# A change to a kernel

A Trainium2 kernel in Tile for eight cores. Each change is traced through the code before it is run; then its result is given, and at the end why.

## The inputs

From the reference program:

~~~python
D_MODEL = 2048
BATCH = 1
SEQ = 512
DEPTH = 1
D_CONV = D_MODEL // 2
CONV_WIDTH = 31
D_POOL = D_MODEL // 2
POOL_WINDOWS = (2, 4, 8, 16)
N_POOL_GROUPS = len(POOL_WINDOWS)
POOL_GROUP_DIM = D_POOL // N_POOL_GROUPS
N_BRANCHES = 2
D_IN_PROJ = 2 * D_CONV + D_POOL + N_BRANCHES * D_MODEL
D_FF = 5632
FFN_CONV_WIDTH = 3
PLE_DIM = 256
EPS = 1e-6
kernel_name = "hybrid_conformer_pool_gated_block"
_drawn_inputs = setup_float32
def setup_float32(seed: int = 0) -> dict:
    key = jax.random.key(0)
    ks = jax.random.split(key, 32)
    nrm = lambda k, shape, scale: jax.random.normal(k, shape, jnp.float32) * scale
    gain = lambda k, n: 1.0 + 0.01 * jax.random.normal(k, (n,), jnp.float32)
    return {
        "x": nrm(ks[0], (BATCH, SEQ, D_MODEL), 1.0),
        "p": nrm(ks[1], (DEPTH, BATCH, SEQ, PLE_DIM), 1.0),
        "mix_pre_g": gain(ks[2], D_MODEL),
        "w_in": nrm(ks[3], (D_MODEL, D_IN_PROJ), D_MODEL ** -0.5),
        "conv_a_w": nrm(ks[4], (CONV_WIDTH, D_CONV), CONV_WIDTH ** -0.5),
        "conv_a_b": nrm(ks[5], (D_CONV,), 0.01),
        "ln_a_g": gain(ks[6], D_CONV),
        "ln_a_b": nrm(ks[7], (D_CONV,), 0.01),
        "w_a_out": nrm(ks[8], (D_CONV, D_MODEL), D_CONV ** -0.5),
        "pool_w": nrm(ks[9], (N_POOL_GROUPS, POOL_GROUP_DIM, POOL_GROUP_DIM), POOL_GROUP_DIM ** -0.5),
        "pool_scale": 1.0 + 0.1 * jax.random.normal(ks[10], (D_POOL,), jnp.float32),
        "w_b_out": nrm(ks[11], (D_POOL, D_MODEL), D_POOL ** -0.5),
        "w_o": nrm(ks[12], (D_MODEL, D_MODEL), D_MODEL ** -0.5),
        "mix_post_g": gain(ks[13], D_MODEL),
        "ffn_pre_g": gain(ks[14], D_MODEL),
        "w_up": nrm(ks[15], (D_MODEL, 2 * D_FF), D_MODEL ** -0.5),
        "conv_f_w": nrm(ks[16], (FFN_CONV_WIDTH, 2 * D_FF), FFN_CONV_WIDTH ** -0.5),
        "conv_f_b": nrm(ks[17], (2 * D_FF,), 0.01),
        "w_down": nrm(ks[18], (D_FF, D_MODEL), D_FF ** -0.5),
        "ffn_post_g": gain(ks[19], D_MODEL),
        "w_ple": nrm(ks[20], (PLE_DIM, D_MODEL), PLE_DIM ** -0.5),
        "w_ple_gate": nrm(ks[21], (D_MODEL, D_MODEL), D_MODEL ** -0.5),
        "ple_post_g": gain(ks[22], D_MODEL),
    }
def setup_float32(seed=0):
    import zlib
    import numpy as np
    out = dict(_drawn_inputs(seed))
    spreads = {}
    factors = {'mix_pre_g': 6.708,
     'conv_a_b': 23.226,
     'ln_a_g': 46.657,
     'ln_a_b': 49.544,
     'mix_post_g': 30.668,
     'ffn_pre_g': 36.441,
     'conv_f_b': 37.076,
     'ffn_post_g': 173.955,
     'ple_post_g': 200.0}
    for name, (base, spread) in spreads.items():
        noise = np.random.default_rng([zlib.crc32(name.encode()), seed]).standard_normal(out[name].shape)
        drawn = base * np.exp(spread * noise) if base else spread * noise
        out[name] = __import__('jax').numpy.asarray(drawn.astype(out[name].dtype))
    for name, factor in factors.items():
        out[name] = (out[name] * factor).astype(out[name].dtype)
    return out
def setup_inputs():
    return {k: jnp.asarray(v).astype(jnp.bfloat16) for k, v in setup_float32(0).items()}
~~~

## The kernel

This version passes the check below.

~~~python
from concourse import bass, mybir
from concourse.masks import make_identity
G8 = [list(range(8))]
BF = mybir.dt.bfloat16
F32 = mybir.dt.float32
F16 = mybir.dt.float16
I32 = mybir.dt.int32
ALU = mybir.AluOpType
AF = mybir.ActivationFunctionType
AX = mybir.AxisListType
EPS = 1e-6
KB = 1024
ALL = ("core_a", "core_b", "hbm")
def input_shard_spec():
    return {
        "conv_a_w": (None, ALL),
        "conv_a_b": (ALL,),
        "ln_a_g": (ALL,),
        "ln_a_b": (ALL,),
        "w_a_out": (None, ALL),
        "w_b_out": (None, ALL),
        "w_o": (ALL, None),
        "w_down": (ALL, None),
    }
def kernel(tc, ins, outs):
    nc = tc.nc
    out = outs[0][0]
    x = ins["x"][0]
    pin = ins["p"][0, 0]
    ds = bass.ds
    pid = nc.sync.partition_id()
    pid_v = nc.vector.partition_id()
    from contextlib import ExitStack
    es = ExitStack()
    cst = es.enter_context(tc.sbuf_pool(name="cst", bufs=1))
    ar = es.enter_context(tc.sbuf_pool(name="arena", bufs=1))
    agp = es.enter_context(tc.sbuf_pool(name="agp", bufs=1))
    wk = es.enter_context(tc.sbuf_pool(name="wk", bufs=2))
    psm = es.enter_context(tc.psum_pool(name="psm", bufs=5))
    pst = es.enter_context(tc.psum_pool(name="pst", bufs=2))
    pss = es.enter_context(tc.psum_pool(name="pss", bufs=1))
    def at(name, shape, off, dt=BF, **kw):
        return ar.tile(shape, dt, name=name, offset=int(off * KB), **kw)
    xt = at("xt", [128, 4, 2048], 0)
    hT = at("hT", [128, 16, 512], 16, F16)
    win_ag = at("win_ag", [128, 16, 128], 32)
    win_av = at("win_av", [128, 16, 128], 36)
    win_b = at("win_b", [128, 16, 128], 40)
    win_ga = at("win_ga", [128, 16, 256], 44)
    win_gb = at("win_gb", [128, 16, 256], 52)
    diag = at("diag", [128, 31, 128], 60)
    poolw = at("poolw", [128, 8, 256], 68)
    wb = at("wb", [128, 8, 256], 72)
    pwT = at("pwT", [128, 8, 256], 76)
    wa = at("wa", [128, 8, 256], 124)
    Wp = at("Wp", [128, 8, 256], 128)
    wo = at("wo", [128, 2, 2048], 132)
    sgt = at("sgt", [128, 4, 512], 140, F16)
    for m in range(4):
        nc.sync.dma_start(out=xt[:, m, :], in_=x[m * 128:(m + 1) * 128, :])
    w_in = ins["w_in"]
    def win_load(t, base, wd):
        nc.sync.dma_start(out=t[:], in_=w_in[:, ds(pid * wd + base, wd)].rearrange("(j p) c -> p j c", p=128))
    prmA = cst.tile([16, 128], BF, name="prmA")
    prmB = cst.tile([102, 128], BF, name="prmB")
    nc.scalar.dma_start(out=prmA[:], in_=ins["mix_pre_g"].rearrange("(r c) -> r c", c=128))
    win_load(win_ag, 1024, 128)
    win_load(win_av, 0, 128)
    win_load(win_b, 2048, 128)
    nc.scalar.dma_start(out=prmB[0:16, :], in_=ins["ffn_pre_g"].rearrange("(r c) -> r c", c=128))
    nc.scalar.dma_start(out=prmB[16:47, :], in_=ins["conv_a_w"][:, :])
    nc.scalar.dma_start(out=prmB[47:48, :], in_=ins["ln_a_g"][:].unsqueeze(0))
    nc.scalar.dma_start(out=prmB[48:49, :], in_=ins["ln_a_b"][:].unsqueeze(0))
    nc.scalar.dma_start(out=prmB[49:57, :], in_=ins["pool_scale"].rearrange("(r c) -> r c", c=128))
    cab = cst.tile([128, 128], BF, name="cab")
    nc.scalar.dma_start(out=cab[:], in_=ins["conv_a_b"][:].partition_broadcast(128))
    win_load(win_ga, 3072, 256)
    win_load(win_gb, 5120, 256)
    cfw = ins["conv_f_w"]
    cfb = ins["conv_f_b"]
    for k in range(3):
        for s in range(2):
            nc.sync.dma_start(
                out=prmB[57 + k * 10 + s * 5:57 + k * 10 + s * 5 + 5, :],
                in_=cfw[k, ds(pid * 704 + s * 5632, 640)].rearrange("(r c) -> r c", c=128))
            nc.sync.dma_start(
                out=prmB[97 + k:98 + k, s * 64:(s + 1) * 64],
                in_=cfw[k, ds(pid * 704 + (s * 5632 + 640), 64)].unsqueeze(0))
    for s in range(2):
        nc.sync.dma_start(
            out=prmB[87 + s * 5:92 + s * 5, :],
            in_=cfb[ds(pid * 704 + s * 5632, 640)].rearrange("(r c) -> r c", c=128))
        nc.sync.dma_start(
            out=prmB[100:101, s * 64:(s + 1) * 64],
            in_=cfb[ds(pid * 704 + (s * 5632 + 640), 64)].unsqueeze(0))
    nc.sync.dma_start(out=poolw[:], in_=ins["pool_w"].rearrange("g (h p) d -> p (g h) d", p=128))
    nc.sync.dma_start(out=wb[:], in_=ins["w_b_out"].rearrange("(j p) c -> p j c", p=128))
    nc.sync.dma_start(out=wa[:], in_=ins["w_a_out"].rearrange("(j p) c -> p j c", p=128))
    nc.sync.dma_start(out=wo[:], in_=ins["w_o"].rearrange("(j p) c -> p j c", p=128))
    xo, pot, gb_ = [], [], []
    for h in range(2):
        t = cst.tile([128, 512], BF, name=f"xo{h}")
        for q in range(4):
            nc.sync.dma_start(out=t[q * 32:(q + 1) * 32, :], in_=x[ds(pid * 32 + h * 256, 32), q * 512:(q + 1) * 512])
        xo.append(t)
        t = cst.tile([32, 256], BF, name=f"po{h}")
        nc.sync.dma_start(out=t[:], in_=pin[ds(pid * 32 + h * 256, 32), :])
        pot.append(t)
    for nm in ("mix_post_g", "ffn_post_g", "ple_post_g"):
        t = cst.tile([128, 512], BF, name=nm)
        for q in range(4):
            nc.sync.dma_start(out=t[q * 32:(q + 1) * 32, :], in_=ins[nm][q * 512:(q + 1) * 512].partition_broadcast(32))
        gb_.append(t)
    identf = cst.tile([128, 128], F32, name="identf")
    make_identity(nc, identf[:])
    ident = cst.tile([128, 128], BF, name="ident")
    nc.vector.tensor_copy(ident[:], identf[:])
    ident16 = cst.tile([128, 128], F16, name="ident16")
    nc.vector.tensor_copy(ident16[:], identf[:])
    sel = cst.tile([128, 2, 32], BF, name="sel")
    nc.gpsimd.memset(sel[:], 0.0)
    base16 = cst.tile([128, 16], F32, name="base16")
    nc.vector.reduce_sum(base16[:], identf[:].rearrange("p (r a) -> p a r", a=16), axis=AX.X)
    for m in range(2):
        nc.vector.tensor_copy(sel[:, m, m * 16:(m + 1) * 16], base16[:])
    base32 = cst.tile([128, 32], F32, name="base32")
    nc.vector.reduce_sum(base32[:], identf[:].rearrange("p (q t) -> p t q", t=32), axis=AX.X)
    comb = cst.tile([128, 4, 32], F32, name="comb")
    nc.vector.tensor_copy(comb[:], base32[:].unsqueeze(1).to_broadcast([128, 4, 32]))
    onesf = cst.tile([128, 128], F32, name="onesf")
    nc.gpsimd.memset(onesf[:], 1.0)
    ctab = cst.tile([128, 8, 4], F32, name="ctab")
    etab = cst.tile([128, 8, 16], F32, name="etab")
    nc.gpsimd.memset(ctab[:], 0.0)
    nc.gpsimd.memset(etab[:], 1.0)
    for g in range(4):
        w = 2 ** (g + 1)
        nc.gpsimd.memset(ctab[:, 2 * g:2 * g + 2, g:g + 1], 1.0 / w)
        for t in range(w - 1):
            nc.gpsimd.memset(etab[:, 2 * g:2 * g + 2, t:t + 1], float(w) / (t + 1))
    cj = cst.tile([128, 4], F32, name="cj")
    ej = cst.tile([128, 16], F32, name="ej")
    nc.vector.tensor_copy(cj[:], ctab[:].rearrange("p a b -> p (a b)")[:, ds(pid_v * 4, 4)])
    nc.vector.tensor_copy(ej[:], etab[:].rearrange("p a b -> p (a b)")[:, ds(pid_v * 16, 16)])
    def rsqrt_of(src, n, scale, tag):
        ms = wk.tile([128, n], F32, name="ms" + tag)
        nc.vector.tensor_scalar(ms[:], src, scale, EPS, ALU.mult, ALU.add)
        hi = wk.tile([128, n], I32, name="hi" + tag)
        nc.vector.tensor_scalar(hi[:], ms[:].bitcast(I32), 1, None, ALU.logical_shift_right)
        yi = wk.tile([128, n], I32, name="yi" + tag)
        nc.vector.tensor_scalar(yi[:], hi[:], -1.0, 1597463007.0, ALU.mult, ALU.add)
        y = yi[:].bitcast(F32)
        for it in range(2):
            t = wk.tile([128, n], F32, name=f"nt{it}" + tag)
            if n == 1:
                nc.vector.scalar_tensor_tensor(t[:], y, ms[:], y, ALU.mult, ALU.mult)
            else:
                nc.vector.tensor_tensor(t[:], y, y, ALU.mult)
                nc.vector.tensor_tensor(t[:], t[:], ms[:], ALU.mult)
            nc.vector.tensor_scalar(t[:], t[:], -0.5, 1.5, ALU.mult, ALU.add)
            y2 = wk.tile([128, n], F32, name=f"ny{it}" + tag)
            nc.vector.tensor_tensor(y2[:], y, t[:], ALU.mult)
            y = y2[:]
        return y
    pA = pst.tile([128, 16], BF, name="tp")
    nc.tensor.transpose(pA[:], prmA[:], ident[0:16, 0:16])
    gT = cst.tile([128, 16], F32, name="gT")
    nc.vector.tensor_copy(gT[:], pA[:])
    junk = at("junk", [128, 2048], 80)
    ssx = cst.tile([128, 4], F32, name="ssx")
    for m in range(4):
        for e in range(2):
            tp = pst.tile([128, 8, 128], BF, name="tp")
            for i in range(8):
                j = e * 8 + i
                nc.tensor.transpose(tp[:, i, :], xt[:, m, j * 128:(j + 1) * 128], ident[:])
            nc.vector.tensor_tensor(
                hT[:, e * 8:(e + 1) * 8, m * 128:(m + 1) * 128], tp[:],
                gT[:, e * 8:(e + 1) * 8].unsqueeze(2).to_broadcast([128, 8, 128]), ALU.mult)
        nc.scalar.activation(junk[:], xt[:, m, :], AF.Square, accum_out=ssx[:, m:m + 1])
    rx = rsqrt_of(ssx[:], 4, 1.0 / 2048, "x")
    rdiag = at("rdiag", [128, 4, 128], 84, F32)
    for m in range(4):
        nc.vector.tensor_scalar(rdiag[:, m, :], identf[:], rx[:, m:m + 1], None, ALU.mult)
    pB = pst.tile([128, 101], BF, name="tp")
    nc.tensor.transpose(pB[:], prmB[0:101, :], ident[0:101, 0:101])
    prm = cst.tile([128, 101], F32, name="prm")
    nc.vector.tensor_copy(prm[:], pB[:])
    g2T = prm[:, 0:16]
    for k in range(31):
        nc.gpsimd.tensor_scalar(diag[:, k, :], identf[:], prm[:, 16 + k:17 + k], None, ALU.mult)
    def proj(wt, c0):
        ps = psm.tile([128, 512], F32, name="mm")
        for k in range(16):
            nc.tensor.matmul(ps[:], wt[:, k, c0:c0 + 128], hT[:, k, :], start=(k == 0), stop=(k == 15))
        return ps
    ps_g = proj(win_ag, 0)
    prb = pss.tile([128, 512], F32, name="st")
    for m in range(4):
        nc.tensor.matmul(prb[:, m * 128:(m + 1) * 128], onesf[:], rdiag[:, m, :], start=True, stop=True)
    rb = at("rb", [128, 512], 104, F32)
    nc.vector.tensor_copy(rb[:], prb[:])
    tg = wk.tile([128, 512], F32, name="f2k", bufs=3)
    nc.vector.tensor_tensor(tg[:], ps_g[:], rb[:], ALU.mult)
    sg = at("sg", [128, 512], 100, F16)
    nc.scalar.activation(sg[:], tg[:], AF.Sigmoid)
    ps_v = proj(win_av, 0)
    tv = at("tv", [128, 512], 102, F16)
    nc.vector.tensor_tensor(tv[:], ps_v[:], rb[:], ALU.mult)
    abuf = at("abuf", [128, 544], 106, F16)
    nc.gpsimd.memset(abuf[:, 0:30], 0.0)
    nc.vector.tensor_tensor(abuf[:, 30:542], tv[:], sg[:], ALU.mult)
    ps_b = proj(win_b, 0)
    pc = psm.tile([128, 4, 128], F32, name="mm")
    for m in range(4):
        for k in range(31):
            nc.tensor.matmul(pc[:, m, :], abuf[:, m * 128 + k:m * 128 + k + 128], diag[:, k, :], start=(k == 0), stop=(k == 30))
    ac = at("ac", [128, 4, 128], 108, F32)
    nc.vector.tensor_tensor(ac[:], pc[:], cab[:].unsqueeze(1).to_broadcast([128, 4, 128]), ALU.add)
    stl = cst.tile([128, 8], F32, name="stl")
    nc.vector.reduce_sum(stl[:, 0:4], ac[:], axis=AX.X)
    for m in range(4):
        junk2 = wk.tile([128, 512], BF, name="junk2", bufs=1)
        nc.scalar.activation(junk2[:, 0:128], ac[:, m, :], AF.Square, accum_out=stl[:, 4 + m:5 + m])
    sta = cst.tile([128, 8, 8], F32, name="sta")
    def allgather(dst, src):
        with tc.collective(replica_groups=G8, shared_outs=[dst], sems=1) as cc:
            (recv,) = cc.sems
            inc = cc.remote_dma_broadcast_einops(dst, src, remote_sem=recv, repeat="R p f -> S p R f")
            cc.wait_inc(recv, inc, acquire=[dst])
    allgather(sta[:], stl[:])
    ub = at("ub", [128, 528], 86, F32)
    nc.gpsimd.memset(ub[:, 0:16], 0.0)
    nc.vector.tensor_tensor(ub[:, 16:528], ps_b[:], rb[:], ALU.mult)
    M = at("M", [128, 512], 93.5, F32)
    sbuf2 = [at(f"s{i}", [128, 528], 88.5 + 2.5 * i, F32) for i in range(2)]
    for t in sbuf2:
        nc.gpsimd.memset(t[:, 0:16], 0.0)
    prev = ub
    for g in range(4):
        sh = 2 ** g
        s = sbuf2[g % 2]
        nc.vector.tensor_tensor(s[:, 16:528], prev[:, 16:528], prev[:, 16 - sh:528 - sh], ALU.add)
        if g == 0:
            nc.vector.tensor_scalar(M[:], s[:, 16:528], cj[:, 0:1], None, ALU.mult)
        else:
            nc.vector.scalar_tensor_tensor(M[:], s[:, 16:528], cj[:, g:g + 1], M[:], ALU.mult, ALU.add)
        prev = s
    nc.vector.tensor_tensor(M[:, 0:16], M[:, 0:16], ej[:], ALU.mult)
    pld = at("pld", [128, 512], 111, F16)
    nc.vector.tensor_tensor(pld[:], M[:], ub[:, 16:528], ALU.subtract)
    pall = agp.tile([128, 8, 512], F16, name="pall", offset=0)
    allgather(pall[:], pld[:])
    for i in range(4):
        ps = proj(win_ga if i < 2 else win_gb, (i % 2) * 128)
        tg = wk.tile([128, 512], F32, name="f2k", bufs=3)
        nc.vector.tensor_tensor(tg[:], ps[:], rb[:], ALU.mult)
        nc.scalar.activation(sgt[:, i, :], tg[:], AF.Sigmoid)
    for g in range(4):
        for dh in range(2):
            tp = pst.tile([128, 2, 128], BF, name="tp")
            for ch in range(2):
                nc.tensor.transpose(tp[:, ch, :], poolw[:, g * 2 + ch, dh * 128:(dh + 1) * 128], ident[:])
            i = g * 2 + dh
            nc.scalar.activation(pwT[:, i, :], tp[:].rearrange("p a b -> p (a b)"), AF.Copy, scale=prm[:, 49 + i:50 + i])
    for g in range(4):
        for ch in range(2):
            ps = psm.tile([128, 256], F32, name="mm")
            for dh in range(2):
                nc.tensor.matmul(ps[:], pwT[:, g * 2 + dh, ch * 128:(ch + 1) * 128], wb[:, g * 2 + dh, :], start=(dh == 0), stop=(dh == 1))
            nc.vector.tensor_copy(Wp[:, g * 2 + ch, :], ps[:])
    sm = cst.tile([128, 8], F32, name="sm")
    nc.vector.reduce_sum(sm[:], sta[:].rearrange("p r s -> p s r"), axis=AX.X)
    mu = cst.tile([128, 4], F32, name="mu")
    nc.vector.tensor_scalar(mu[:], sm[:, 0:4], 1.0 / 1024, None, ALU.mult)
    mu2 = cst.tile([128, 4], F32, name="mu2")
    nc.vector.tensor_tensor(mu2[:], mu[:], mu[:], ALU.mult)
    var = cst.tile([128, 4], F32, name="var")
    nc.vector.scalar_tensor_tensor(var[:], sm[:, 4:8], 1.0 / 1024, mu2[:], ALU.mult, ALU.subtract)
    nc.vector.tensor_scalar(var[:], var[:], 0.0, None, ALU.max)
    rl = rsqrt_of(var[:], 4, 1.0, "l")
    zt = at("zt", [128, 4, 128], 110, F16)
    tpz = pst.tile([128, 4, 128], F16, name="tp")
    for m in range(4):
        nc.vector.tensor_scalar(zt[:, m, :], ac[:, m, :], mu[:, m:m + 1], rl[:, m:m + 1], ALU.subtract, ALU.mult)
        nc.tensor.transpose(tpz[:, m, :], zt[:, m, :], ident16[:])
    lng, lnb = prm[:, 47:48], prm[:, 48:49]
    salu = at("salu", [128, 512], 112, F16)
    for h in range(2):
        zz = tpz[:, h * 2:(h + 1) * 2, :].rearrange("p a b -> p (a b)")
        sz = wk.tile([128, 256], F16, name="b1k", bufs=5)
        nc.scalar.activation(sz[:], zz, AF.Sigmoid, bias=lnb, scale=lng)
        hz = wk.tile([128, 256], F16, name="b1k", bufs=5)
        nc.vector.tensor_scalar(hz[:], zz, lng, lnb, ALU.mult, ALU.add)
        nc.vector.tensor_tensor(salu[:, h * 256:(h + 1) * 256], hz[:], sz[:], ALU.mult)
    sall = []
    for h in range(2):
        t = agp.tile([128, 8, 256], F16, name=f"sall{h}", offset=(8 + 4 * h) * KB)
        allgather(t[:], salu[:, h * 256:(h + 1) * 256])
        sall.append(t)
    w_up = ins["w_up"]
    wup = []
    for kq in range(4):
        t = ar.tile([128, 4, 1408], BF, name=f"wup{kq}", offset=kq * 11264)
        for s in range(2):
            nc.sync.dma_start(
                out=t[:, :, s * 704:(s + 1) * 704],
                in_=w_up[kq * 512:(kq + 1) * 512, ds(pid * 704 + s * 5632, 704)].rearrange("(j p) c -> p j c", p=128))
        wup.append(t)
    wpg = []
    for k in range(16):
        t = at(f"wpg{k}", [128, 2048], 80 + 4 * k)
        wpg.append(t)
    for k in range(11):
        nc.sync.dma_start(out=wpg[k][:], in_=ins["w_ple_gate"][k * 128:(k + 1) * 128, :])
    def alltoall(dst, src):
        with tc.collective(replica_groups=G8, shared_outs=[dst], sems=1) as cc:
            (recv,) = cc.sems
            inc = cc.remote_dma_broadcast_einops(dst, src, remote_sem=recv, rearrange="R (S a) m f -> S (R a) m f")
            cc.wait_inc(recv, inc, acquire=[dst])
    flip = [0]
    def evac(dst, src):
        flip[0] ^= 1
        if flip[0]:
            nc.vector.tensor_copy(dst, src)
        else:
            nc.scalar.copy(dst, src)
    rcv_o = []
    for h in range(2):
        hs = slice(h * 256, (h + 1) * 256)
        mT = wk.tile([128, 2, 256], F16, name="b1k", bufs=5)
        pyb = psm.tile([128, 2, 256], F32, name="mm")
        for nt in range(2):
            for r in range(8):
                nc.tensor.matmul(pyb[:, nt, :], Wp[:, r, nt * 128:(nt + 1) * 128], pall[:, r, hs], start=(r == 0), stop=(r == 7))
        t2 = wk.tile([128, 2, 256], F16, name="b1k", bufs=5)
        nc.vector.tensor_tensor(t2[:], pyb[:], sgt[:, 2:4, hs], ALU.mult)
        pya = psm.tile([128, 2, 256], F32, name="mm")
        for nt in range(2):
            for r in range(8):
                nc.tensor.matmul(pya[:, nt, :], wa[:, r, nt * 128:(nt + 1) * 128], sall[h][:, r, :], start=(r == 0), stop=(r == 7))
        t1 = wk.tile([128, 2, 256], F16, name="b1k", bufs=5)
        nc.vector.tensor_tensor(t1[:], pya[:], sgt[:, 0:2, hs], ALU.mult)
        for nt in range(2):
            nc.vector.tensor_tensor(
                mT[:, nt, :].rearrange("p (m s a) -> p s m a", m=2, s=8),
                t1[:, nt, :].rearrange("p (s m a) -> p s m a", m=2, s=8),
                t2[:, nt, :].rearrange("p (s m a) -> p s m a", m=2, s=8), ALU.add)
        big = at(f"bigo{h}", [128, 2, 2048], 44 + 8 * h, F16)
        for m in range(2):
            for ch in range(4):
                ps = psm.tile([128, 512], F32, name="mm")
                for k in range(2):
                    nc.tensor.matmul(ps[:], mT[:, k, m * 128:(m + 1) * 128], wo[:, k, ch * 512:(ch + 1) * 512], start=(k == 0), stop=(k == 1))
                evac(big[:, m, ch * 512:(ch + 1) * 512], ps[:])
        rc = at(f"rcvo{h}", [128, 2, 2048], 60 + 8 * h, F16)
        alltoall(rc[:], big[:])
        rcv_o.append(rc)
    for k in range(11, 16):
        nc.sync.dma_start(out=wpg[k][:], in_=ins["w_ple_gate"][k * 128:(k + 1) * 128, :])
    def reduce8(rc):
        po = psm.tile([128, 512], F32, name="mm")
        for m in range(2):
            for q in range(4):
                nc.tensor.matmul(po[q * 32:(q + 1) * 32, :], sel[:, m, :], rc[:, m, q * 512:(q + 1) * 512],
                                 start=(m == 0), stop=(m == 1), tile_position=(0, q * 32))
        return po
    def row_rstd(src, tag):
        ss = wk.tile([128, 1], F32, name="ss")
        jk = wk.tile([128, 512], BF, name="junk2", bufs=1)
        nc.scalar.activation(jk[:], src, AF.Square, accum_out=ss[:])
        pt = pss.tile([128, 1], F32, name="st")
        nc.tensor.matmul(pt[:], comb[:].rearrange("p q t -> p (q t)"), ss[:], start=True, stop=True)
        return rsqrt_of(pt[:], 1, 1.0 / 2048, "n")
    x1 = []
    h2a = []
    for h in range(2):
        po = reduce8(rcv_o[h])
        r = row_rstd(po[:], "o")
        t = wk.tile([128, 512], F32, name="f2k", bufs=3)
        nc.vector.scalar_tensor_tensor(t[:], po[:], r, gb_[0][:], ALU.mult, ALU.mult)
        xx = cst.tile([128, 512], F32, name=f"x1_{h}")
        nc.vector.tensor_tensor(xx[:], t[:], xo[h][:], ALU.add)
        x1.append(xx)
        r2 = row_rstd(xx[:], "h")
        hh = wk.tile([128, 512], F16, name="b1k", bufs=5)
        nc.vector.tensor_scalar(hh[:], xx[:], r2, None, ALU.mult)
        tp = pst.tile([128, 4, 4, 32], F16, name="tp")
        for b in range(4):
            nc.tensor.transpose(tp[:, b].rearrange("p q t -> p (q t)"), hh[:, b * 128:(b + 1) * 128], ident16[:])
        hm = wk.tile([128, 4, 4, 32], F16, name="b1k", bufs=5)
        nc.vector.tensor_tensor(hm[:], tp[:], g2T.rearrange("p (q b) -> p b q", b=4).unsqueeze(3).to_broadcast([128, 4, 4, 32]), ALU.mult)
        t = agp.tile([128, 8, 512], F16, name=f"h2a{h}", offset=8 * h * KB)
        allgather(t[:], hm[:].rearrange("p b q t -> p (b q t)"))
        h2a.append(t)
    wd = at("wd", [128, 6, 2048], 44)
    nc.sync.dma_start(out=wd[:, 0:3, :], in_=ins["w_down"][0:384, :].rearrange("(j p) c -> p j c", p=128))
    nc.sync.dma_start(out=wd[:, 3:5, :], in_=ins["w_down"][384:640, :].rearrange("(j p) c -> p j c", p=128))
    nc.sync.dma_start(out=wd[0:64, 5, :], in_=ins["w_down"][640:704, :])
    halo = cst.tile([128, 11, 2], F32, name="halo")
    acts = []
    for h in range(2):
        act = at(f"act{h}", [128, 6, 256], 68 + 4 * h)
        hv = h2a[h][:].rearrange("p r (b q t) -> p r b q t", b=4, q=4)
        for i, j in enumerate([0, 5, 1, 6, 2, 7, 3, 8, 4, 9, 10]):
            ps = psm.tile([128, 512], F32, name="mm")
            if h == 0:
                nc.vector.memset(ps[:, 0:2], 0.0)
            else:
                nc.vector.tensor_copy(ps[:, 0:2], halo[:, j, :])
            for k in range(16):
                wt = wup[k // 4][:, k % 4, :]
                rhs = hv[:, :, k % 4, k // 4, :]
                if j < 10:
                    c0 = j * 128 if j < 5 else 704 + (j - 5) * 128
                    nc.tensor.matmul(ps[:, 2:258], wt[:, c0:c0 + 128], rhs, start=(k == 0), stop=(k == 15))
                else:
                    for s in range(2):
                        c0 = 640 + 704 * s
                        nc.tensor.matmul(ps[64 * s:64 * s + 64, 2:258], wt[:, c0:c0 + 64], rhs, start=(k == 0), stop=(k == 15), tile_position=(0, 64 * s))
            if h == 0:
                nc.vector.tensor_copy(halo[:, j, :], ps[:, 256:258])
            if j < 10:
                cw = [prm[:, 57 + k * 10 + j:58 + k * 10 + j] for k in range(3)]
                cb = prm[:, 87 + j:88 + j]
            else:
                cw = [prm[:, 97 + k:98 + k] for k in range(3)]
                cb = prm[:, 100:101]
            c3 = wk.tile([128, 256], F32, name="c3", bufs=4)
            nc.scalar.activation(c3[:], ps[:, 2:258], AF.Identity, bias=cb, scale=cw[2])
            nc.vector.scalar_tensor_tensor(c3[:], ps[:, 1:257], cw[1], c3[:], ALU.mult, ALU.add)
            nc.vector.scalar_tensor_tensor(c3[:], ps[:, 0:256], cw[0], c3[:], ALU.mult, ALU.add)
            if j < 5:
                gl = wk.tile([128, 256], F32, name="gl")
                nc.scalar.activation(gl[:], c3[:], AF.Gelu_apprx_tanh)
            elif j < 10:
                nc.vector.tensor_tensor(
                    act[:, j - 5, :].rearrange("p (m s a) -> p s m a", m=2, s=8),
                    gl[:].rearrange("p (s m a) -> p s m a", m=2, s=8),
                    c3[:].rearrange("p (s m a) -> p s m a", m=2, s=8), ALU.mult)
            else:
                gl = wk.tile([128, 256], F32, name="gl")
                nc.scalar.activation(gl[0:64, :], c3[0:64, :], AF.Gelu_apprx_tanh)
                nc.vector.tensor_tensor(
                    act[0:64, 5, :].rearrange("p (m s a) -> p s m a", m=2, s=8),
                    gl[0:64, :].rearrange("p (s m a) -> p s m a", m=2, s=8),
                    c3[64:128, :].rearrange("p (s m a) -> p s m a", m=2, s=8), ALU.mult)
        acts.append(act)
    wple = at("wple", [128, 2, 2048], 32)
    nc.sync.dma_start(out=wple[:], in_=ins["w_ple"].rearrange("(j p) c -> p j c", p=128))
    rcv_f = []
    for h in range(2):
        big = at(f"bigf{h}", [128, 2, 2048], 8 * h)
        for m in range(2):
            for ch in range(4):
                ps = psm.tile([128, 512], F32, name="mm")
                for k in range(6):
                    kp = 128 if k < 5 else 64
                    nc.tensor.matmul(ps[:], acts[h][0:kp, k, m * 128:(m + 1) * 128], wd[0:kp, k, ch * 512:(ch + 1) * 512], start=(k == 0), stop=(k == 5))
                evac(big[:, m, ch * 512:(ch + 1) * 512], ps[:])
        rc = at(f"rcvf{h}", [128, 2, 2048], 16 + 8 * h)
        alltoall(rc[:], big[:])
        rcv_f.append(rc)
    for h in range(2):
        pf = reduce8(rcv_f[h])
        r = row_rstd(pf[:], "f")
        t = wk.tile([128, 512], F32, name="f2k", bufs=3)
        nc.vector.scalar_tensor_tensor(t[:], pf[:], r, gb_[1][:], ALU.mult, ALU.mult)
        x2b = wk.tile([128, 512], F16, name="b1k", bufs=5)
        nc.vector.tensor_tensor(x2b[:], t[:], x1[h][:], ALU.add)
        nc.vector.tensor_tensor(x1[h][:], t[:], x1[h][:], ALU.add)
        tp = pst.tile([128, 4, 128], F16, name="tp")
        for b in range(4):
            nc.tensor.transpose(tp[:, b, :], x2b[:, b * 128:(b + 1) * 128], ident16[:])
        x2T = wk.tile([128, 4, 4, 32], F16, name="b1k", bufs=5)
        nc.vector.tensor_copy(x2T[:].rearrange("p b q t -> p b (q t)"), tp[:])
        tpp = pst.tile([128, 2, 32], BF, name="tp")
        for k in range(2):
            nc.tensor.transpose(tpp[:, k, :], pot[h][:, k * 128:(k + 1) * 128], ident[0:32, 0:32])
        pT = wk.tile([128, 2, 32], BF, name="pT")
        nc.vector.tensor_copy(pT[:], tpp[:])
        pp = psm.tile([128, 512], F32, name="mm")
        for k in range(2):
            for q in range(4):
                nc.tensor.matmul(pp[q * 32:(q + 1) * 32, :], pT[:, k, :], wple[:, k, q * 512:(q + 1) * 512], start=(k == 0), stop=(k == 1), tile_position=(0, q * 32))
        pe = psm.tile([128, 512], F32, name="mm")
        for k in range(16):
            for q in range(4):
                nc.tensor.matmul(pe[q * 32:(q + 1) * 32, :], x2T[:, k % 4, k // 4, :], wpg[k][:, q * 512:(q + 1) * 512], start=(k == 0), stop=(k == 15), tile_position=(0, q * 32))
        sp = wk.tile([128, 512], F32, name="f2k", bufs=3)
        nc.scalar.activation(sp[:], pe[:], AF.Sigmoid)
        e = wk.tile([128, 512], F32, name="f2k", bufs=3)
        nc.vector.tensor_tensor(e[:], pp[:], sp[:], ALU.mult)
        r = row_rstd(e[:], "e")
        t = wk.tile([128, 512], F32, name="f2k", bufs=3)
        nc.vector.scalar_tensor_tensor(t[:], e[:], r, gb_[2][:], ALU.mult, ALU.mult)
        fo = wk.tile([128, 512], BF, name="b1k", bufs=5)
        nc.vector.tensor_tensor(fo[:], t[:], x1[h][:], ALU.add)
        ev = agp.tile([128, 8, 512], BF, name=f"ev{h}", offset=8 * h * KB)
        allgather(ev[:], fo[:])
        for q in range(4):
            eng = nc.sync if q % 2 else nc.scalar
            eng.dma_start(
                out=out[h * 256:(h + 1) * 256, q * 512:(q + 1) * 512].rearrange("(r t) f -> t r f", t=32),
                in_=ev[q * 32:(q + 1) * 32, :, :])
    es.close()
~~~

## The check

Each version is built for the chip and then run in the instruction-level simulator with its race detector on. The run must end, and the outputs must be finite and agree with the reference within bounds. A version can fail by a data race, a semaphore race, a deadlock, NaN or inf, wrong values, a read of memory that it has not written, or a refusal by the build. The simulator fills memory that was never written with NaN and refuses most reads of bytes that still belong to an earlier tile. Tile gives a tile its slot at its first write; tiles of one tag take their slots in the order in which the code first writes them, while other ready work may be reordered; a deadlock over slots is found when the kernel is built.

## Change 1, to the kernel above

~~~diff
--- before.py
+++ after.py
@@ -42,29 +42,34 @@
     def at(name, shape, off, dt=BF, **kw):
         return ar.tile(shape, dt, name=name, offset=int(off * KB), **kw)
     xt = at("xt", [128, 4, 2048], 0)
-    hT = at("hT", [128, 16, 512], 16, F16)
-    win_ag = at("win_ag", [128, 16, 128], 32)
-    win_av = at("win_av", [128, 16, 128], 36)
-    win_b = at("win_b", [128, 16, 128], 40)
-    win_ga = at("win_ga", [128, 16, 256], 44)
-    win_gb = at("win_gb", [128, 16, 256], 52)
-    diag = at("diag", [128, 31, 128], 60)
-    poolw = at("poolw", [128, 8, 256], 68)
-    wb = at("wb", [128, 8, 256], 72)
-    pwT = at("pwT", [128, 8, 256], 76)
-    wa = at("wa", [128, 8, 256], 124)
-    Wp = at("Wp", [128, 8, 256], 128)
-    wo = at("wo", [128, 2, 2048], 132)
-    sgt = at("sgt", [128, 4, 512], 140, F16)
-    for m in range(4):
-        nc.sync.dma_start(out=xt[:, m, :], in_=x[m * 128:(m + 1) * 128, :])
+    hT = at("hT", [128, 16, 512], 50, F16)
+    win_ag = at("win_ag", [128, 16, 128], 16)
+    win_av = at("win_av", [128, 16, 128], 20)
+    win_b = at("win_b", [128, 16, 128], 24)
+    win_ga = at("win_ga", [128, 16, 256], 66)
+    win_gb = at("win_gb", [128, 16, 256], 74)
+    diag = at("diag", [128, 31, 128], 82)
+    poolw = at("poolw", [128, 8, 256], 90)
+    wb = at("wb", [128, 8, 256], 94)
+    pwT = at("pwT", [128, 8, 256], 98)
+    wa = at("wa", [128, 8, 256], 126)
+    Wp = at("Wp", [128, 8, 256], 130)
+    wo = at("wo", [128, 2, 2048], 134)
+    sgt = at("sgt", [128, 2, 4, 256], 142, F16)
     w_in = ins["w_in"]
     def win_load(t, base, wd):
         nc.sync.dma_start(out=t[:], in_=w_in[:, ds(pid * wd + base, wd)].rearrange("(j p) c -> p j c", p=128))
     prmA = cst.tile([16, 128], BF, name="prmA")
-    prmB = cst.tile([102, 128], BF, name="prmB")
+    prmB = cst.tile([57, 128], BF, name="prmB")
+    prmC = cst.tile([44, 128], BF, name="prmC")
+    def x_load(m):
+        nc.sync.dma_start(out=xt[:, m, :], in_=x[m * 128:(m + 1) * 128, :])
     nc.scalar.dma_start(out=prmA[:], in_=ins["mix_pre_g"].rearrange("(r c) -> r c", c=128))
+    x_load(0)
+    x_load(1)
     win_load(win_ag, 1024, 128)
+    x_load(2)
+    x_load(3)
     win_load(win_av, 0, 128)
     win_load(win_b, 2048, 128)
     nc.scalar.dma_start(out=prmB[0:16, :], in_=ins["ffn_pre_g"].rearrange("(r c) -> r c", c=128))
@@ -76,27 +81,27 @@
     nc.scalar.dma_start(out=cab[:], in_=ins["conv_a_b"][:].partition_broadcast(128))
     win_load(win_ga, 3072, 256)
     win_load(win_gb, 5120, 256)
+    nc.sync.dma_start(out=poolw[:], in_=ins["pool_w"].rearrange("g (h p) d -> p (g h) d", p=128))
+    nc.sync.dma_start(out=wb[:], in_=ins["w_b_out"].rearrange("(j p) c -> p j c", p=128))
+    nc.sync.dma_start(out=wa[:], in_=ins["w_a_out"].rearrange("(j p) c -> p j c", p=128))
+    nc.sync.dma_start(out=wo[:], in_=ins["w_o"].rearrange("(j p) c -> p j c", p=128))
     cfw = ins["conv_f_w"]
     cfb = ins["conv_f_b"]
     for k in range(3):
         for s in range(2):
             nc.sync.dma_start(
-                out=prmB[57 + k * 10 + s * 5:57 + k * 10 + s * 5 + 5, :],
+                out=prmC[k * 10 + s * 5:k * 10 + s * 5 + 5, :],
                 in_=cfw[k, ds(pid * 704 + s * 5632, 640)].rearrange("(r c) -> r c", c=128))
             nc.sync.dma_start(
-                out=prmB[97 + k:98 + k, s * 64:(s + 1) * 64],
+                out=prmC[40 + k:41 + k, s * 64:(s + 1) * 64],
                 in_=cfw[k, ds(pid * 704 + (s * 5632 + 640), 64)].unsqueeze(0))
     for s in range(2):
         nc.sync.dma_start(
-            out=prmB[87 + s * 5:92 + s * 5, :],
+            out=prmC[30 + s * 5:35 + s * 5, :],
             in_=cfb[ds(pid * 704 + s * 5632, 640)].rearrange("(r c) -> r c", c=128))
         nc.sync.dma_start(
-            out=prmB[100:101, s * 64:(s + 1) * 64],
+            out=prmC[43:44, s * 64:(s + 1) * 64],
             in_=cfb[ds(pid * 704 + (s * 5632 + 640), 64)].unsqueeze(0))
-    nc.sync.dma_start(out=poolw[:], in_=ins["pool_w"].rearrange("g (h p) d -> p (g h) d", p=128))
-    nc.sync.dma_start(out=wb[:], in_=ins["w_b_out"].rearrange("(j p) c -> p j c", p=128))
-    nc.sync.dma_start(out=wa[:], in_=ins["w_a_out"].rearrange("(j p) c -> p j c", p=128))
-    nc.sync.dma_start(out=wo[:], in_=ins["w_o"].rearrange("(j p) c -> p j c", p=128))
     xo, pot, gb_ = [], [], []
     for h in range(2):
         t = cst.tile([128, 512], BF, name=f"xo{h}")
@@ -111,6 +116,16 @@
         for q in range(4):
             nc.sync.dma_start(out=t[q * 32:(q + 1) * 32, :], in_=ins[nm][q * 512:(q + 1) * 512].partition_broadcast(32))
         gb_.append(t)
+    w_up = ins["w_up"]
+    wup = [ar.tile([128, 4, 1408], BF, name=f"wup{kq}", offset=o * KB) for kq, o in enumerate((0, 16, 28, 39))]
+    def wup_load(kq):
+        r = []
+        for s in range(2):
+            r.append(nc.sync.dma_start(
+                out=wup[kq][:, :, s * 704:(s + 1) * 704],
+                in_=w_up[kq * 512:(kq + 1) * 512, ds(pid * 704 + s * 5632, 704)].rearrange("(j p) c -> p j c", p=128)))
+        return r
+    wup_load(2)
     identf = cst.tile([128, 128], F32, name="identf")
     make_identity(nc, identf[:])
     ident = cst.tile([128, 128], BF, name="ident")
@@ -166,7 +181,7 @@
     nc.tensor.transpose(pA[:], prmA[:], ident[0:16, 0:16])
     gT = cst.tile([128, 16], F32, name="gT")
     nc.vector.tensor_copy(gT[:], pA[:])
-    junk = at("junk", [128, 2048], 80)
+    junk = at("junk", [128, 2048], 102)
     ssx = cst.tile([128, 4], F32, name="ssx")
     for m in range(4):
         for e in range(2):
@@ -174,40 +189,47 @@
             for i in range(8):
                 j = e * 8 + i
                 nc.tensor.transpose(tp[:, i, :], xt[:, m, j * 128:(j + 1) * 128], ident[:])
+            hs = slice(m * 128, (m + 1) * 128)
+            nv = 8 if e == 0 else 4
             nc.vector.tensor_tensor(
-                hT[:, e * 8:(e + 1) * 8, m * 128:(m + 1) * 128], tp[:],
-                gT[:, e * 8:(e + 1) * 8].unsqueeze(2).to_broadcast([128, 8, 128]), ALU.mult)
+                hT[:, e * 8:e * 8 + nv, hs], tp[:, 0:nv, :],
+                gT[:, e * 8:e * 8 + nv].unsqueeze(2).to_broadcast([128, nv, 128]), ALU.mult)
+            for i in range(nv, 8):
+                nc.scalar.activation(hT[:, e * 8 + i, hs], tp[:, i, :], AF.Copy, scale=gT[:, e * 8 + i:e * 8 + i + 1])
         nc.scalar.activation(junk[:], xt[:, m, :], AF.Square, accum_out=ssx[:, m:m + 1])
     rx = rsqrt_of(ssx[:], 4, 1.0 / 2048, "x")
-    rdiag = at("rdiag", [128, 4, 128], 84, F32)
+    rdiag = at("rdiag", [128, 4, 128], 123, F32)
     for m in range(4):
         nc.vector.tensor_scalar(rdiag[:, m, :], identf[:], rx[:, m:m + 1], None, ALU.mult)
-    pB = pst.tile([128, 101], BF, name="tp")
-    nc.tensor.transpose(pB[:], prmB[0:101, :], ident[0:101, 0:101])
-    prm = cst.tile([128, 101], F32, name="prm")
+    pB = pst.tile([128, 57], BF, name="tp")
+    nc.tensor.transpose(pB[:], prmB[:], ident[0:57, 0:57])
+    prm = cst.tile([128, 57], F32, name="prm")
     nc.vector.tensor_copy(prm[:], pB[:])
     g2T = prm[:, 0:16]
     for k in range(31):
-        nc.gpsimd.tensor_scalar(diag[:, k, :], identf[:], prm[:, 16 + k:17 + k], None, ALU.mult)
+        nc.vector.tensor_scalar(diag[:, k, :], ident[:], prm[:, 16 + k:17 + k], None, ALU.mult)
     def proj(wt, c0):
         ps = psm.tile([128, 512], F32, name="mm")
         for k in range(16):
             nc.tensor.matmul(ps[:], wt[:, k, c0:c0 + 128], hT[:, k, :], start=(k == 0), stop=(k == 15))
         return ps
-    ps_g = proj(win_ag, 0)
+    ps_g = psm.tile([128, 512], F32, name="mm")
+    for h in range(2):
+        for k in range(16):
+            nc.tensor.matmul(ps_g[:, h * 256:(h + 1) * 256], win_ag[:, k, :], hT[:, k, h * 256:(h + 1) * 256], start=(k == 0), stop=(k == 15))
     prb = pss.tile([128, 512], F32, name="st")
     for m in range(4):
         nc.tensor.matmul(prb[:, m * 128:(m + 1) * 128], onesf[:], rdiag[:, m, :], start=True, stop=True)
-    rb = at("rb", [128, 512], 104, F32)
+    rb = at("rb", [128, 512], 114, F32)
     nc.vector.tensor_copy(rb[:], prb[:])
     tg = wk.tile([128, 512], F32, name="f2k", bufs=3)
     nc.vector.tensor_tensor(tg[:], ps_g[:], rb[:], ALU.mult)
-    sg = at("sg", [128, 512], 100, F16)
+    sg = at("sg", [128, 512], 112, F16)
     nc.scalar.activation(sg[:], tg[:], AF.Sigmoid)
     ps_v = proj(win_av, 0)
-    tv = at("tv", [128, 512], 102, F16)
+    tv = at("tv", [128, 512], 113, F16)
     nc.vector.tensor_tensor(tv[:], ps_v[:], rb[:], ALU.mult)
-    abuf = at("abuf", [128, 544], 106, F16)
+    abuf = at("abuf", [128, 544], 116, F16)
     nc.gpsimd.memset(abuf[:, 0:30], 0.0)
     nc.vector.tensor_tensor(abuf[:, 30:542], tv[:], sg[:], ALU.mult)
     ps_b = proj(win_b, 0)
@@ -215,7 +237,7 @@
     for m in range(4):
         for k in range(31):
             nc.tensor.matmul(pc[:, m, :], abuf[:, m * 128 + k:m * 128 + k + 128], diag[:, k, :], start=(k == 0), stop=(k == 30))
-    ac = at("ac", [128, 4, 128], 108, F32)
+    ac = at("ac", [128, 4, 128], 118, F32)
     nc.vector.tensor_tensor(ac[:], pc[:], cab[:].unsqueeze(1).to_broadcast([128, 4, 128]), ALU.add)
     stl = cst.tile([128, 8], F32, name="stl")
     nc.vector.reduce_sum(stl[:, 0:4], ac[:], axis=AX.X)
@@ -223,17 +245,21 @@
         junk2 = wk.tile([128, 512], BF, name="junk2", bufs=1)
         nc.scalar.activation(junk2[:, 0:128], ac[:, m, :], AF.Square, accum_out=stl[:, 4 + m:5 + m])
     sta = cst.tile([128, 8, 8], F32, name="sta")
-    def allgather(dst, src):
+    sends = {}
+    def after(d, prev):
+        tc.add_manual_dep(d.ins, prev.ins.name, mybir.DependencyInfo(mybir.DependencyClass.Sync, mybir.DependencyReason.DATA), reason="dma turn")
+    def allgather(dst, src, key):
         with tc.collective(replica_groups=G8, shared_outs=[dst], sems=1) as cc:
             (recv,) = cc.sems
             inc = cc.remote_dma_broadcast_einops(dst, src, remote_sem=recv, repeat="R p f -> S p R f")
+            sends[key] = cc.last_trigger
             cc.wait_inc(recv, inc, acquire=[dst])
-    allgather(sta[:], stl[:])
-    ub = at("ub", [128, 528], 86, F32)
+    allgather(sta[:], stl[:], "stats")
+    ub = at("ub", [128, 528], 102, F32)
     nc.gpsimd.memset(ub[:, 0:16], 0.0)
     nc.vector.tensor_tensor(ub[:, 16:528], ps_b[:], rb[:], ALU.mult)
-    M = at("M", [128, 512], 93.5, F32)
-    sbuf2 = [at(f"s{i}", [128, 528], 88.5 + 2.5 * i, F32) for i in range(2)]
+    M = at("M", [128, 512], 109.5, F32)
+    sbuf2 = [at(f"s{i}", [128, 528], 104.5 + 2.5 * i, F32) for i in range(2)]
     for t in sbuf2:
         nc.gpsimd.memset(t[:, 0:16], 0.0)
     prev = ub
@@ -247,15 +273,21 @@
             nc.vector.scalar_tensor_tensor(M[:], s[:, 16:528], cj[:, g:g + 1], M[:], ALU.mult, ALU.add)
         prev = s
     nc.vector.tensor_tensor(M[:, 0:16], M[:, 0:16], ej[:], ALU.mult)
-    pld = at("pld", [128, 512], 111, F16)
+    pld = at("pld", [128, 512], 121, F16)
     nc.vector.tensor_tensor(pld[:], M[:], ub[:, 16:528], ALU.subtract)
     pall = agp.tile([128, 8, 512], F16, name="pall", offset=0)
-    allgather(pall[:], pld[:])
-    for i in range(4):
-        ps = proj(win_ga if i < 2 else win_gb, (i % 2) * 128)
-        tg = wk.tile([128, 512], F32, name="f2k", bufs=3)
-        nc.vector.tensor_tensor(tg[:], ps[:], rb[:], ALU.mult)
-        nc.scalar.activation(sgt[:, i, :], tg[:], AF.Sigmoid)
+    allgather(pall[:], pld[:], "pld")
+    def gates(h):
+        hs = slice(h * 256, (h + 1) * 256)
+        for i in range(2):
+            ps = psm.tile([128, 2, 256], F32, name="mm")
+            for nt in range(2):
+                for k in range(16):
+                    nc.tensor.matmul(ps[:, nt, :], (win_ga, win_gb)[i][:, k, nt * 128:(nt + 1) * 128], hT[:, k, hs], start=(k == 0), stop=(k == 15))
+            tg = wk.tile([128, 2, 256], F32, name="f2k", bufs=3)
+            nc.vector.tensor_tensor(tg[:], ps[:], rb[:, hs].unsqueeze(1).to_broadcast([128, 2, 256]), ALU.mult)
+            nc.scalar.activation(sgt[:, h, 2 * i:2 * i + 2, :], tg[:], AF.Sigmoid)
+    gates(0)
     for g in range(4):
         for dh in range(2):
             tp = pst.tile([128, 2, 128], BF, name="tp")
@@ -279,13 +311,13 @@
     nc.vector.scalar_tensor_tensor(var[:], sm[:, 4:8], 1.0 / 1024, mu2[:], ALU.mult, ALU.subtract)
     nc.vector.tensor_scalar(var[:], var[:], 0.0, None, ALU.max)
     rl = rsqrt_of(var[:], 4, 1.0, "l")
-    zt = at("zt", [128, 4, 128], 110, F16)
+    zt = at("zt", [128, 4, 128], 120, F16)
     tpz = pst.tile([128, 4, 128], F16, name="tp")
     for m in range(4):
         nc.vector.tensor_scalar(zt[:, m, :], ac[:, m, :], mu[:, m:m + 1], rl[:, m:m + 1], ALU.subtract, ALU.mult)
         nc.tensor.transpose(tpz[:, m, :], zt[:, m, :], ident16[:])
     lng, lnb = prm[:, 47:48], prm[:, 48:49]
-    salu = at("salu", [128, 512], 112, F16)
+    salu = at("salu", [128, 512], 122, F16)
     for h in range(2):
         zz = tpz[:, h * 2:(h + 1) * 2, :].rearrange("p a b -> p (a b)")
         sz = wk.tile([128, 256], F16, name="b1k", bufs=5)
@@ -296,23 +328,16 @@
     sall = []
     for h in range(2):
         t = agp.tile([128, 8, 256], F16, name=f"sall{h}", offset=(8 + 4 * h) * KB)
-        allgather(t[:], salu[:, h * 256:(h + 1) * 256])
+        allgather(t[:], salu[:, h * 256:(h + 1) * 256], f"silu{h}")
         sall.append(t)
-    w_up = ins["w_up"]
-    wup = []
-    for kq in range(4):
-        t = ar.tile([128, 4, 1408], BF, name=f"wup{kq}", offset=kq * 11264)
-        for s in range(2):
-            nc.sync.dma_start(
-                out=t[:, :, s * 704:(s + 1) * 704],
-                in_=w_up[kq * 512:(kq + 1) * 512, ds(pid * 704 + s * 5632, 704)].rearrange("(j p) c -> p j c", p=128))
-        wup.append(t)
-    wpg = []
-    for k in range(16):
-        t = at(f"wpg{k}", [128, 2048], 80 + 4 * k)
-        wpg.append(t)
-    for k in range(11):
-        nc.sync.dma_start(out=wpg[k][:], in_=ins["w_ple_gate"][k * 128:(k + 1) * 128, :])
+    for d in wup_load(3):
+        after(d, sends["pld"])
+    for kq in (0, 1):
+        for d in wup_load(kq):
+            after(d, sends["silu1"])
+    wpg = [at(f"wpg{k}", [128, 2048], o) for k, o in enumerate([106 + 4 * i for i in range(10)] + [58 + 4 * i for i in range(6)])]
+    def wpg_load(k):
+        return nc.sync.dma_start(out=wpg[k][:], in_=ins["w_ple_gate"][k * 128:(k + 1) * 128, :])
     def alltoall(dst, src):
         with tc.collective(replica_groups=G8, shared_outs=[dst], sems=1) as cc:
             (recv,) = cc.sems
@@ -328,36 +353,36 @@
     rcv_o = []
     for h in range(2):
         hs = slice(h * 256, (h + 1) * 256)
+        if h == 1:
+            gates(1)
         mT = wk.tile([128, 2, 256], F16, name="b1k", bufs=5)
         pyb = psm.tile([128, 2, 256], F32, name="mm")
         for nt in range(2):
             for r in range(8):
                 nc.tensor.matmul(pyb[:, nt, :], Wp[:, r, nt * 128:(nt + 1) * 128], pall[:, r, hs], start=(r == 0), stop=(r == 7))
         t2 = wk.tile([128, 2, 256], F16, name="b1k", bufs=5)
-        nc.vector.tensor_tensor(t2[:], pyb[:], sgt[:, 2:4, hs], ALU.mult)
+        nc.vector.tensor_tensor(t2[:], pyb[:], sgt[:, h, 2:4, :], ALU.mult)
         pya = psm.tile([128, 2, 256], F32, name="mm")
         for nt in range(2):
             for r in range(8):
                 nc.tensor.matmul(pya[:, nt, :], wa[:, r, nt * 128:(nt + 1) * 128], sall[h][:, r, :], start=(r == 0), stop=(r == 7))
         t1 = wk.tile([128, 2, 256], F16, name="b1k", bufs=5)
-        nc.vector.tensor_tensor(t1[:], pya[:], sgt[:, 0:2, hs], ALU.mult)
+        nc.vector.tensor_tensor(t1[:], pya[:], sgt[:, h, 0:2, :], ALU.mult)
         for nt in range(2):
             nc.vector.tensor_tensor(
                 mT[:, nt, :].rearrange("p (m s a) -> p s m a", m=2, s=8),
                 t1[:, nt, :].rearrange("p (s m a) -> p s m a", m=2, s=8),
                 t2[:, nt, :].rearrange("p (s m a) -> p s m a", m=2, s=8), ALU.add)
-        big = at(f"bigo{h}", [128, 2, 2048], 44 + 8 * h, F16)
+        big = at(f"bigo{h}", [128, 2, 2048], 50 + 8 * h, F16)
         for m in range(2):
             for ch in range(4):
                 ps = psm.tile([128, 512], F32, name="mm")
                 for k in range(2):
                     nc.tensor.matmul(ps[:], mT[:, k, m * 128:(m + 1) * 128], wo[:, k, ch * 512:(ch + 1) * 512], start=(k == 0), stop=(k == 1))
                 evac(big[:, m, ch * 512:(ch + 1) * 512], ps[:])
-        rc = at(f"rcvo{h}", [128, 2, 2048], 60 + 8 * h, F16)
+        rc = at(f"rcvo{h}", [128, 2, 2048], 66 + 8 * h, F16)
         alltoall(rc[:], big[:])
         rcv_o.append(rc)
-    for k in range(11, 16):
-        nc.sync.dma_start(out=wpg[k][:], in_=ins["w_ple_gate"][k * 128:(k + 1) * 128, :])
     def reduce8(rc):
         po = psm.tile([128, 512], F32, name="mm")
         for m in range(2):
@@ -391,16 +416,24 @@
         hm = wk.tile([128, 4, 4, 32], F16, name="b1k", bufs=5)
         nc.vector.tensor_tensor(hm[:], tp[:], g2T.rearrange("p (q b) -> p b q", b=4).unsqueeze(3).to_broadcast([128, 4, 4, 32]), ALU.mult)
         t = agp.tile([128, 8, 512], F16, name=f"h2a{h}", offset=8 * h * KB)
-        allgather(t[:], hm[:].rearrange("p b q t -> p (b q t)"))
+        allgather(t[:], hm[:].rearrange("p b q t -> p (b q t)"), f"h2{h}")
         h2a.append(t)
-    wd = at("wd", [128, 6, 2048], 44)
-    nc.sync.dma_start(out=wd[:, 0:3, :], in_=ins["w_down"][0:384, :].rearrange("(j p) c -> p j c", p=128))
-    nc.sync.dma_start(out=wd[:, 3:5, :], in_=ins["w_down"][384:640, :].rearrange("(j p) c -> p j c", p=128))
-    nc.sync.dma_start(out=wd[0:64, 5, :], in_=ins["w_down"][640:704, :])
+    wd = at("wd", [128, 6, 2048], 82)
+    wdl = [
+        nc.sync.dma_start(out=wd[:, 0:3, :], in_=ins["w_down"][0:384, :].rearrange("(j p) c -> p j c", p=128)),
+        nc.sync.dma_start(out=wd[:, 3:5, :], in_=ins["w_down"][384:640, :].rearrange("(j p) c -> p j c", p=128)),
+        nc.sync.dma_start(out=wd[0:64, 5, :], in_=ins["w_down"][640:704, :]),
+    ]
+    for d in wdl + [wpg_load(k) for k in range(16)]:
+        after(d, sends["h21"])
+    pC = pst.tile([128, 44], BF, name="tp")
+    nc.tensor.transpose(pC[:], prmC[:], ident[0:44, 0:44])
+    prc = cst.tile([128, 44], F32, name="prc")
+    nc.vector.tensor_copy(prc[:], pC[:])
     halo = cst.tile([128, 11, 2], F32, name="halo")
     acts = []
     for h in range(2):
-        act = at(f"act{h}", [128, 6, 256], 68 + 4 * h)
+        act = at(f"act{h}", [128, 6, 256], 11 if h == 0 else 146)
         hv = h2a[h][:].rearrange("p r (b q t) -> p r b q t", b=4, q=4)
         for i, j in enumerate([0, 5, 1, 6, 2, 7, 3, 8, 4, 9, 10]):
             ps = psm.tile([128, 512], F32, name="mm")
@@ -421,11 +454,11 @@
             if h == 0:
                 nc.vector.tensor_copy(halo[:, j, :], ps[:, 256:258])
             if j < 10:
-                cw = [prm[:, 57 + k * 10 + j:58 + k * 10 + j] for k in range(3)]
-                cb = prm[:, 87 + j:88 + j]
+                cw = [prc[:, k * 10 + j:k * 10 + j + 1] for k in range(3)]
+                cb = prc[:, 30 + j:31 + j]
             else:
-                cw = [prm[:, 97 + k:98 + k] for k in range(3)]
-                cb = prm[:, 100:101]
+                cw = [prc[:, 40 + k:41 + k] for k in range(3)]
+                cb = prc[:, 43:44]
             c3 = wk.tile([128, 256], F32, name="c3", bufs=4)
             nc.scalar.activation(c3[:], ps[:, 2:258], AF.Identity, bias=cb, scale=cw[2])
             nc.vector.scalar_tensor_tensor(c3[:], ps[:, 1:257], cw[1], c3[:], ALU.mult, ALU.add)
@@ -446,11 +479,11 @@
                     gl[0:64, :].rearrange("p (s m a) -> p s m a", m=2, s=8),
                     c3[64:128, :].rearrange("p (s m a) -> p s m a", m=2, s=8), ALU.mult)
         acts.append(act)
-    wple = at("wple", [128, 2, 2048], 32)
+    wple = at("wple", [128, 2, 2048], 50)
     nc.sync.dma_start(out=wple[:], in_=ins["w_ple"].rearrange("(j p) c -> p j c", p=128))
     rcv_f = []
     for h in range(2):
-        big = at(f"bigf{h}", [128, 2, 2048], 8 * h)
+        big = at(f"bigf{h}", [128, 2, 2048], 28 * h)
         for m in range(2):
             for ch in range(4):
                 ps = psm.tile([128, 512], F32, name="mm")
@@ -458,7 +491,7 @@
                     kp = 128 if k < 5 else 64
                     nc.tensor.matmul(ps[:], acts[h][0:kp, k, m * 128:(m + 1) * 128], wd[0:kp, k, ch * 512:(ch + 1) * 512], start=(k == 0), stop=(k == 5))
                 evac(big[:, m, ch * 512:(ch + 1) * 512], ps[:])
-        rc = at(f"rcvf{h}", [128, 2, 2048], 16 + 8 * h)
+        rc = at(f"rcvf{h}", [128, 2, 2048], 16 + 20 * h)
         alltoall(rc[:], big[:])
         rcv_f.append(rc)
     for h in range(2):
@@ -497,7 +530,7 @@
         fo = wk.tile([128, 512], BF, name="b1k", bufs=5)
         nc.vector.tensor_tensor(fo[:], t[:], x1[h][:], ALU.add)
         ev = agp.tile([128, 8, 512], BF, name=f"ev{h}", offset=8 * h * KB)
-        allgather(ev[:], fo[:])
+        allgather(ev[:], fo[:], f"out{h}")
         for q in range(4):
             eng = nc.sync if q % 2 else nc.scalar
             eng.dma_start(
~~~

### Trace

1. Hunks in order.
- Arena offsets: hT moves to 50 KiB, win_ag/av/b to 16/20/24, win_ga/gb to 66/74, diag to 82, poolw/wb/pwT to 90/94/98, wa/Wp/wo to 126/130/134. sgt becomes [128, 2, 4, 256] at 142.
- prmB shrinks to 57 rows; new prmC has 44 rows. The x loads interleave with win loads, and the poolw/wb/wa/wo loads move earlier.
- wup tiles are made earlier, at 0/16/28/39, and wup2 is loaded at once.
- The hT scaling is split between VectorE and ScalarE. pB/prm shrink, diag is built on VectorE, and ps_g runs in two halves.
- rb, sg, tv, abuf, ac, ub, M, s0/s1, pld, zt, salu, junk and rdiag move to 102..125.
- `allgather` takes a key and records `cc.last_trigger`; `after` adds Sync edges.
- The gates become `gates(h)`: `gates(0)` before the pool weights, `gates(1)` inside the second trip of the mixing loop.
- bigo{h} goes to 50+8h, rcvo{h} to 66+8h; wpg, wd, wple, act, bigf and rcvf are re-placed.
- prc replaces prm for the FFN convolution.

2. Are all prmC rows written before its transpose? Rows `k*10 + s*5` .. +5 for k=0..2, s=0..1 cover 0..29. Rows `30 + s*5` cover 30..39. Rows 40, 41, 42 and 43 are each written in two 64-column halves. That is 44 rows, and `ident[0:44, 0:44]` matches. prmB gets 0:16, 16:47, 47, 48 and 49:57, which is 57 rows. The prc indices for j<10 are `k*10+j`, bias `30+j`; for j=10 they are 40+k and 43. These match the rows.

3. hT scaling: for e=0, nv=8 and the ScalarE loop is empty. For e=1, nv=4, VectorE writes chunks 8..11 and ScalarE writes 12..15 with `scale=gT[:, e * 8 + i:...]`, i=4..7, so columns 12..15. All 16 chunks are covered. Both engines read one PSUM tile, which would be a bank collision if they ran together; the Trainium skill's PSUM page names even read against read as an error. Tile serializes two engines on one bank within a tensor, so this closes.

4. ps_g halves: h=0 accumulates k=0..15 into columns 0..255, then h=1 starts with `start=(k == 0)` in the same bank. The second start clears the written-bits of the whole bank, but the first group is already complete and its data stay. No later matmul adds to columns 0..255.

5. Are the dtypes in diag legal? `ident` is bf16 in SBUF, the scalar is an fp32 [128,1] column, and the output is bf16. VectorE converts on load. Off-diagonal entries are zero, and diagonal entries are the bf16 weights themselves.

6. Early arena ranges. xt 0–16; win_ag/av/b 16–28; wup2 28–39 (4·1408·2 = 11264 B = 11 KiB); wup3 39–50; hT 50–66 (16·512·2 = 16384 B); win_ga 66–74; win_gb 74–82; diag 82–89.75. wup0 0–11 follows xt, wup1 16–27 follows the win tiles, and neither old tile is read later in the code. In the scratch, ub 102–104.06 and s0 104.5–106.56 follow junk 102–106. s1 107–109.06, M 109.5–111.5, sg 112, tv 113, rb 114–116, abuf 116–117.06, ac 118–120, zt 120, pld 121, salu 122 and rdiag 123–125 are disjoint.

7. Space: the arena ends at act1, 146 + 3 = 149 KiB, against 144 before. cst is about 15 KiB, wk about 20 KiB, agp 16 KiB. The total is near 200 KiB of about 208, so it fits.

8. The order of the mixing loop against hT. `gates(0)` reads `hT[:, k, 0:256]`. The loop body for h=0 ends with `big = at("bigo0", ..., 50 + 8 * h, F16)` and `evac(big[...], ps[:])`. In the trip h=1, `if h == 1: gates(1)` reads `hT[:, k, 256:512]` and win_ga/win_gb. bigo0 is 2·2048·2 = 8 KiB, so 50–58. That lies inside hT's 50–66. rcvo0 at 66–74 is exactly win_ga. Question: does bigo0 overwrite hT before `gates(1)` reads it, or must it wait?

9. Tile makes a release per tile which depends on all of its accessors. hT's accessors include the 64 matmuls of `gates(1)`. bigo0 takes its range at its first write, the first evac of h=0, so that evac must wait for hT's release. A silent overwrite is therefore not the result; the h=0 evacs wait for the `gates(1)` matmuls.

10. Can the `gates(1)` matmuls run ahead of the h=0 evacs? Their operands (hT, win_ga, win_gb) are ready. Their destination is `ps = psm.tile([128, 2, 256], F32, name="mm")`, of tag mm with `bufs=5`. Tiles of one tag get their first write in code order. The h=0 trip writes pyb, pya, then 2·4 = 8 ps tiles before the first `gates(1)` tile.

11. Slots by hand. pyb and pya are read by the t2 and t1 multiplies and freed. The eight output tiles ps(m=0, ch=0..3) and ps(m=1, ch=0..3) follow. The first five take the five slots. Each is freed only by its evac into bigo0. The first evac waits for hT's release, so none of the five is freed. The sixth, ps(m=1, ch=1), has no slot; it is followed by two more, and only then by the `gates(1)` tile. So `gates(1)` cannot write, hT is not released, bigo0 gets no range, and the evacs do not run. The cycle is closed: hT release → `gates(1)` → mm slot → evac → bigo0 → hT release.

12. Could five slots be enough some other way? Eight tiles precede the gate tile and a free slot must follow them, so nine would be needed for `gates(1)`'s first tile. The pst and pss pools are not involved. Reordering of ready work does not help, since the order of first writes within the tag is fixed.

13. A second blocked place: `alltoall(rc[:], big[:])` for h=0 writes rcvo0 at 66–74, on win_ga, which `gates(1)` still reads. It would wait for the same matmuls, but it does not by itself hold an mm slot.

14. Later placement, briefly. wpg0..9 cover 106–146 and wpg10..15 cover 58–82; wd covers 82–106; wple 50–58; act0 11–14; bigf 0–8 and 28–36; rcvf 16–24 and 36–44. act0 lies beside wup0 (0–11) and below wup1 (16). wpg and wd come after the last reads of wa, Wp, wo, sgt and rcvo in code order. The edges on `sends["h21"]` point to an earlier instruction. What `cc.last_trigger` returns is not printed.

15. Weighing. The parameter rows, hT split, bank use and space total all close. The one fault is the placement of bigo0 in hT's range while `gates(1)`, coded after bigo0's writes, still reads hT. With five mm slots and eight output tiles in between, it has no schedule at all, so it precedes any value or race question. Forecast: a deadlock over slots, found when the kernel is built.

Verdict before the run: it deadlocks (chance of passing: 4 in 100).

### Result

The version deadlocked.

~~~text
concourse.bass_interp.DeadlockException: Deadlock detected!
Tile bigo0_939 (needed by I-943, InstTensorCopy from kernel.py::350) is waiting for a slot of tag 'offset=51200 bytes=8192 bufs=1 align_bytes=32' of pool 'arena' (bufs=1); live tiles on the bytes of that tag's free slots: hT_120.
Tile mm_960 (needed by I-961, InstMatmult from kernel.py::381) is waiting for a slot of tag 'mm' (without tag= or offset=, a tile's tag is its name) of pool 'psm' (bufs=5); all of that tag's slots are held by mm_940, mm_944, mm_948, mm_952, mm_956.
Tile rcvo0_972 (needed by I-973, InstRemoteDMABroadcastHostgenTriggerAnt from kernel.py::342) is waiting for a slot of tag 'offset=67584 bytes=8192 bufs=1 align_bytes=32' of pool 'arena' (bufs=1); all of that tag's slots are held by win_ga_124.
If the tiles on a line above must be live at the same time, raise bufs= for their tag or give some of them another tag.
If tiles on the same bytes must be live at the same time, give one of them other bytes, for example with offset= or a larger ring window.
Core 0, ins I-962, InstMatmult from kernel.py::381 deadlocked waiting for instruction I-961, InstMatmult from kernel.py::381 to start in instruction I-962
Core 0, ins I-963, InstTensorCopy from kernel.py::352 deadlocked waiting for instruction I-962, InstMatmult from kernel.py::381 to complete in instruction I-963
Core 0, ins I-965, InstMatmult from kernel.py::381 deadlocked waiting for instruction I-961, InstMatmult from kernel.py::381 to start in instruction I-965
Core 0, ins I-967, InstTensorCopy from kernel.py::350 deadlocked waiting for instruction I-966, InstMatmult from kernel.py::381 to complete in instruction I-967
Core 0, ins I-967, InstTensorCopy from kernel.py::350 deadlocked waiting for instruction I-961, InstMatmult from kernel.py::381 to start in instruction I-967
Core 0, ins I-970, InstMatmult from kernel.py::381 deadlocked waiting for instruction I-969, InstMatmult from concourse/ker
~~~

## Trying a fix

Steps 9 to 11 and 13 found it: bigo0_939 waits for hT_120, mm_960 for five unevacuated tiles, rcvo0_972 for win_ga_124. Both first-trip buffers need bytes unused by `gates(1)`: 82–98, where diag, poolw and wb are finished. Moving only bigo0 would leave rcvo0 on win_ga.

~~~diff
--- before.py
+++ after.py
@@ -374,5 +374,5 @@
                 t1[:, nt, :].rearrange("p (s m a) -> p s m a", m=2, s=8),
                 t2[:, nt, :].rearrange("p (s m a) -> p s m a", m=2, s=8), ALU.add)
-        big = at(f"bigo{h}", [128, 2, 2048], 50 + 8 * h, F16)
+        big = at(f"bigo{h}", [128, 2, 2048], 82 if h == 0 else 58, F16)
         for m in range(2):
             for ch in range(4):
@@ -381,5 +381,5 @@
                     nc.tensor.matmul(ps[:], mT[:, k, m * 128:(m + 1) * 128], wo[:, k, ch * 512:(ch + 1) * 512], start=(k == 0), stop=(k == 1))
                 evac(big[:, m, ch * 512:(ch + 1) * 512], ps[:])
-        rc = at(f"rcvo{h}", [128, 2, 2048], 66 + 8 * h, F16)
+        rc = at(f"rcvo{h}", [128, 2, 2048], 90 if h == 0 else 74, F16)
         alltoall(rc[:], big[:])
         rcv_o.append(rc)
~~~

bigo0 takes 82–90 and rcvo0 90–98, so neither waits for `gates(1)` and the mm tiles drain. bigo1 and rcvo1 are first written after those gates. wd at 82–106 comes later in code than both `reduce8` calls on `rcv_o`, and the arena still ends at 149 KiB. The remaining risk is a race or wrong value that the deadlock hid, for example among the manual edges or re-placed receive tiles; the ranges show none. Chance of passing: 86 in 100.

The patched version passed the check.

The pass confirms that the new ranges remove the deadlock; the patched version was not run on a chip. The patch cures the fault for the check and gives up no part of the change. "Both first-trip buffers need bytes unused by `gates(1)`" overstates it: `rcvo0` on `win_ga` would only wait for `gates(1)`, which needs nothing from that exchange. No run tested moving `bigo0` alone. The printed lines show no further place to mend.

## Why change 1 failed

The case rests on two rules of Tile: a tile placed on an earlier tile's bytes waits for that tile's last use, even one coded further down, and tiles of one tag are first written in code order. Before the change `bigo0` also lay on an operand of the gates, `win_ga` at 44–52, but all four gate projections stood before the loop.

On a chip. The build stops while the instructions are being ordered, so no program exists and nothing reaches a chip.

The trace in hindsight. The forecast was right, and by the real cause. Steps 8 to 11 decide it and hold: the order of `bigo0` and `gates(1)` on the bytes of `hT`, then five slots against eight output tiles. Step 13 also holds: the wait of `rcvo0` is real but holds no mm slot, so it does not close the cycle.

Step 14 left open what `cc.last_trigger` returns, whose definition is not printed. The patched version keeps those edges and passes the check, so they build and do not stop the run there. Steps 2 to 7 concern lines that the patched version shares.

To carry over. When a change moves a reader later in program order, check each tile placed on that reader's operands in between: if its first write must wait for the reader, count whether the intervening tiles of the tag that the reader writes to that this wait keeps held reach `bufs`, which leaves the reader no slot.
